# A change to a kernel

A Trainium2 kernel in raw Bass. Each change is traced through the code before it is run; then its result is given, and at the end why.

## The inputs

From the reference program:

~~~python
D_MODEL = 1024
BATCH = 1
SEQ = 1024
DEPTH = 1
PLE_DIM = 256
MLA_HEADS = 8
QK_NOPE = 64
QK_ROPE = 32
V_HEAD = 64
Q_LORA = 384
KV_LORA = 256
ROPE_THETA = 10000.0
Q_BLOCK = 128
SSM_WIDTH = 512
SSM_GROUP = 16
SSM_GROUPS = SSM_WIDTH // SSM_GROUP
SSM_STATE = 64
DT_MIN = 1e-3
DT_MAX = 1e-1
D_FF = 2816
LN_EPS = 1e-5
RMS_EPS = 1e-6
ALPHA = (2.0 * DEPTH) ** 0.25
BETA = (8.0 * DEPTH) ** -0.25
MLA_WIDTH = MLA_HEADS * V_HEAD
SPLIT_POINTS = (Q_LORA,
                Q_LORA + KV_LORA,
                Q_LORA + KV_LORA + QK_ROPE,
                Q_LORA + KV_LORA + QK_ROPE + SSM_WIDTH,
                Q_LORA + KV_LORA + QK_ROPE + SSM_WIDTH + D_MODEL)
IN_COLS = Q_LORA + KV_LORA + QK_ROPE + SSM_WIDTH + 2 * D_MODEL
_first_inputs = first_inputs
_narrow_inputs = first_inputs
CTX_LEN = 256
GRID_W = 64
N_MIXERS = 4
BRANCH_W = D_MODEL // 2
MIX_W = N_MIXERS * BRANCH_W
HEAD_DIM = 64
N_HEADS_A = BRANCH_W // HEAD_DIM
A_CONV = 4
RG_C = 8.0
B_CONV = 3
def setup_inputs(seed=0):
    out = dict(first_inputs(seed))
    for name, value in second_inputs(seed + 1).items():
        if name != "x":
            out[name + "_2"] = value
    return out
def setup_inputs(seed=0):
    import zlib
    import numpy as np
    out = dict(_drawn_inputs(seed))
    spreads = {}
    factors = {'ctx_2': 64.0,
     'c_ctx_2': 64.0,
     'mod_b_2': 8.0,
     'norm_g_2': 8.0,
     'a_wr_2': 64.0,
     'a_br_2': 64.0,
     'a_wi_2': 52.696,
     'a_bi_2': 64.0,
     'a_lam_2': 40.088,
     'b_conv_2': 3.737,
     'c_conv_2': 25.252,
     'c_ln_g_2': 200.0,
     'c_ln_b_2': 200.0,
     'c_pw_2': 7.765,
     'c_pw_b_2': 200.0,
     'd_w_2': 4.682,
     'd_b_2': 200.0,
     'd_scale_2': 31.169,
     'a_conv_2': 8.0}
    for name, (base, spread) in spreads.items():
        noise = np.random.default_rng([zlib.crc32(name.encode()), seed]).standard_normal(out[name].shape)
        drawn = base * np.exp(spread * noise) if base else spread * noise
        out[name] = __import__('jax').numpy.asarray(drawn.astype(out[name].dtype))
    for name, factor in factors.items():
        out[name] = (out[name] * factor).astype(out[name].dtype)
    return out
~~~

## The kernel

This version passes the check below. Parts that the changes do not touch are left out, as marked.

~~~python
import itertools
import numpy as np
import concourse.bass as bass
from concourse import mybir
from concourse.alu_op_type import AluOpType as ALU
F32 = mybir.dt.float32
F32R = mybir.dt.float32r
I32 = mybir.dt.int32
ACT = mybir.ActivationFunctionType
AX = mybir.AxisListType
ALPHA = 2.0 ** 0.25
LN_EPS = 1e-5
# ... lines 13 to 15 left out
NSPLIT, NHS, NTMP = 5, 5, 5
KB = 1024
LNS = ("ln1", "ln2", "ln3", "ln4")
# ... lines 19 to 23 left out
SUMMED = ("ln1", 1), ("ln2", 0), ("ln2", 1), ("ln3", 1), ("ln4", 0)
STATES = (((1, 0), (1, 1)), ((0, 0), (1, 2), (0, 1)), ((1, 3), (0, 2), (1, 4)), ((0, 3), (1, 5), (0, 4)),
          ((1, 6), (0, 5), (1, 7)), ((0, 6), (0, 7)))
# ... lines 27 to 33 stand in the diff
        out.append(("m6", n))
        if n == 2:
            out.append(("down", 0))
        out += [("m5", n), ("m7", n)]
        if 2 < n < 19 and n % 2 == 0:
            out.append(("down", n // 2 - 1))
        if with_mod:
# ... lines 41 to 47 stand in the diff
def hid_slot(f):
    return f % 2 if f < 20 else f - 17
class Signal:
    def __init__(self, sem, step):
        self.sem, self.step, self.n, self.at, self.strict = sem, step, 0, {}, False
    def inc(self, *event):
        self.n += self.step
        self.at[event] = self.n
        return self.sem, self.step
    def same(self, *event):
        self.at[event] = self.n
# ... lines 59 to 63 left out
    def wait_ge(self, *events):
        for sem, value in events:
            if value > self.seen.get(sem.name, 0):
                self.seen[sem.name] = value
                self.do.wait_ge(sem, value)
class Silent:
    def wait_ge(self, *a, **k):
        return self
# ... lines 72 to 74 left out
class Ring:
    def __init__(self, n):
        self.n, self.at, self.ends, self.slot, self.before = n, 0, {}, {}, {}
    def resize(self, n):
        at = self.at % self.n
        self.at, self.n = at if at < n else 0, n
    def restart(self):
        self.at, self.ends = 0, {}
    def take(self, use, *ends):
        i = self.at % self.n
        self.at += 1
        self.slot[use], self.before[use] = i, self.ends.get(i, ())
        self.ends[i] = ends
        return i
    def skip(self):
        self.at += 1
    def free(self, use):
        return [sig(*event) for sig, *event in self.before.get(use, ())]
class Form:
    def __init__(self, kind, loads, piece):
        self.kind, self.loads, self.piece = kind, loads, piece
        self.places, self.before, self.raws = (), [], []
    def column(self):
        return 512 * (self.places[0] % 2) if self.kind != "split" else 0
    def slot(self):
        return self.places[0] // 2
def lay_out(entries):
    forms, order, at, lying, base = [], [0, 1, 2, 3, 4], 0, {}, None
    ring, turn = (), 0
# ... lines 104 to 110 stand in the diff
            ring, turn = [2 * k + i for k in base[:3] for i in range(2)], 0
        if zone == "ring":
# ... lines 113 to 115 left out
        elif zone == "first":
            k = base[len([x for x in entries[:u] if x[1] == "first" and x[2][0] >= loads[0] - 3 and x[2][0] < loads[0]])]
            f.places = (2 * k, 2 * k + 1)
        elif zone == "ahead":
            f.places = (2 * base[4] + piece,)
        elif zone == "turning":
            f.places = (ring[turn % 6],)
            turn += 1
# ... lines 124 to 136 left out
        f.before = sorted({lying[p] for p in f.places if p in lying})
        for p in f.places:
            lying[p] = u
    ends = {}
    for u, f in enumerate(forms):
        for n in f.loads if f.kind not in ("s2", "s4") else ():
            ends[n] = u
    slots, held, earlier = {}, {}, {}
    for u, f in enumerate(forms):
        for n in f.loads:
            if n in slots:
                continue
            some = range(4) if entries[u][1] in ("turning", "ahead") else range(3)
            k = min(some, key=lambda k: (ends[held[k]] if k in held else -1, k))
            slots[n] = k
            if k in held:
                earlier[n] = held[k]
                assert ends[held[k]] < u
# ... lines 155 to 161 stand in the diff
        self.forms, self.taken, self.halved, self.left = forms, 0, 0, set()
        self.limit = len(forms)
    def take(self):
        self.taken += 1
        return self.taken - 1
    def next_half(self):
        while self.halved < self.limit:
            f = self.forms[self.halved]
# ... lines 170 to 176 stand in the diff
    return slice(512 * h, 512 * h + 512)
def group3(out, pairs, first=True, last=True):
# ... lines 179 to 182 left out
def build(nc, t, plan):
    base = -(-nc.sbuf_base // 64) * 64
    forms, raw_slots, raw_earlier, raw_ends = lay_out(plan)
# ... lines 186 to 190 left out
    mm = signal("matmul_done", 1)
    ac = signal("activation_done", 1)
    ve = signal("vector_done", 1)
    po = signal("pool_done", 1)
    w_hi = signal("weight_hi_done", 1)
    w_lo = signal("weight_lo_done", 1)
    def dma(name):
        return signal("dma_" + name, 16)
    def at(name, kb, shape, dt):
        return nc.alloc_sbuf_tensor_at(name, shape, dt, offset=base + int(kb * KB))
    def scratch(name, shape):
        return nc.dram_tensor(name, shape, F32).ap()
    PS = nc.alloc_psum_tensor("PS", [128, 8, 512], F32)
# ... lines 204 to 209 left out
    ident = at("ident", 52, [128, 128], F32)
    ones = at("ones", 52.5, [128, 128], F32)
# ... lines 212 to 214 left out
    X = at("X", 56, [128, 8, 1024], F32)
    XS = at("XS", 88, [128, 2, 8, 1024], F32R)
# ... lines 217 to 223 stand in the diff
    scri = at("scri", 179, [128, 32], I32)
    LAM = at("LAM", 179.125, [128, 3, 32], F32)
# ... lines 226 to 235 left out
    S = at("S", 56, [128, 32, 2, 128], F32)
# ... lines 237 to 280 left out
    CV = at("CV", 152, [128, 4, 1024], F32)
# ... lines 282 to 285 left out
    CNT = at("CNT", 206, [128, 4, 80], F32)
    RW = at("RW", 168, [128, 6, 1024], F32)
# ... lines 288 to 294 stand in the diff
    AB = COLB[:, 152:184]
    MC = COLB[:, 184:312].rearrange("p (g a b) -> p g a b", a=2, b=2)
# ... lines 297 to 303 left out
    sum_at, sum_free, sum_old = {}, {}, {}
    s2_before, s4_before = [], []
# ... lines 306 to 318 stand in the diff
        T1[name] = (u, at(f"T1h_{name}", a, [128, 4, 512], F32R), at(f"T1l_{name}", b, [128, 4, 512], F32R),
                    at(f"T1f_{name}", b, [128, 4, 512], F32))
    def col(name, j=0, n=1):
        o = t["coloff"][name] + j
        return COL[:, o:o + n]
    def blk(u, c, w=128):
        k, o = forms[u].slot(), forms[u].column() + c
        return WS[:, k, 0, o:o + w], WS[:, k, 1, o:o + w]
    def tile_in(n, c=0, w=1024):
        return RAW[:, raw_slots[n], c:c + w] if raw_slots[n] < 3 else RAWX[:, c:c + w]
    def raw(u, c=0, w=1024):
        return tile_in(forms[u].loads[0], c, w)
# ... lines 331 to 343 left out
    def loaded(u):
        return [landed(n) for n in forms[u].loads]
# ... lines 346 to 356 left out
    def bank(*use):
        return PS[:, banks.slot.get(use, 0), :]
# ... lines 359 to 411 left out
    def tensor(e):
# ... lines 413 to 418 left out
        def mms(items):
            for out, l, r, first, last in items:
                done = d.matmul(out, l, r, start=first, stop=last)
            return done
        def trs(items):
            for out, x, idn in items:
                done = d.transpose(out, x, idn)
            return done
        def release(u):
            w.left.add(u)
            mm.same("unit", u)
        def product8(u, h, use, tag, pair=xs_pair, beside=False, within=False):
            if h == 1 and not beside:
                flush()
            e.wait_ge(w_hi(u), w_lo(u), *banks.free(use))
# ... lines 434 to 441 left out
        def product(u, c, n, x_hi, x_lo, h, use, *ready):
            e.wait_ge(w_hi(u), w_lo(u), *banks.free(use), *ready)
            mms(group3(bank(*use), [(blk(u, c + 128 * k), (x_hi[:, k, half(h)], x_lo[:, k, half(h)]))
                                    for k in range(n)])).then_inc(*mm.inc(*use))
        def square_sum(name, h, n, src, width=512):
            use = ("sq", name, h)
            banks.take(use, (ac, "rs", name, h))
            e.wait_ge(ve("ones"), *banks.free(use))
            for k in range(n):
                e.wait_ge(ac("sq", name, h, k))
                mms([(bank(*use)[:, 0:width], ones[:], src(k), k == 0, k == n - 1)]).then_inc(*mm.inc("sq", name, h, k))
        def norm(name, h):
            mean, var = (name, "mean", h), (name, "var", h)
            banks.take(mean, (ve, name, "mean", h))
            e.wait_ge(ve("ones"), ve(name, "sum", 7, h), *banks.free(mean))
            mms([(bank(*mean), ones[:], HELD[:, h, :], True, True)]).then_inc(*mm.inc(*mean))
            banks.take(var, (ac, "rs", name, h))
            yield
            if (name, h) in SUMMED:
                yield
                e.wait_ge(ve(name, "sqs", 7, h), *banks.free(var))
                mms([(bank(*var), ones[:], squares(name, 0, h), True, True)]).then_inc(*mm.inc(name, "var", 7, h))
            else:
                e.wait_ge(*banks.free(var))
                for k in range(8):
# ... lines 467 to 469 left out
                    mms([(bank(*var), ones[:], squares(name, k, h), k == 0, k == 7)]).then_inc(*mm.inc(name, "var", k, h))
# ... lines 471 to 473 left out
        def merge_norm(h):
            mean, var = ("ln2", "mean", h), ("ln2", "var", h)
            banks.take(mean, (ve, "ln2", "mean", h))
            e.wait_ge(ve("ones"), ve("ln2", "sum", 7, h), *banks.free(mean))
            mms([(bank(*mean), ones[:], HELD[:, h, :], True, True)]).then_inc(*mm.inc(*mean))
# ... lines 479 to 481 left out
            mms([(bank(*var), ones[:], squares("ln2", 0, h), True, True)]).then_inc(*mm.inc("ln2", "var", 7, h))
            yield
# ... lines 484 to 503 stand in the diff
            t1, turned_rows = T1[name][0], {"m6": "T2", "m5": "T1", "m7": "T3", "m4": "T4"}
# ... lines 505 to 519 left out
            def m_step(what, n):
                u, use = w.take(), (name, what, n)
                banks.take(use, m_done(*use))
                e.wait_ge(w_hi(u), w_lo(u), *banks.free(use))
                if n == 2 and what in turned_rows:
                    e.wait_ge(ac(name, turned_rows[what], 3), ve(name, turned_rows[what], 3))
                mms(group3(bank(*use), [(blk(u, 128 * k), (rows[what](0, k), rows[what](1, k))) for k in range(4)])).then_inc(
# ... lines 527 to 530 left out
            def down_one(g, m, h, parts):
# ... lines 532 to 534 left out
                for u, _ in parts:
                    e.wait_ge(w_hi(u), w_lo(u))
                for f in fs:
                    e.wait_ge(ac(name, "hs", f, h), ve(name, "hs", f, h))
                mms(group3(bank(*use), [(blk(u, c), (HS[:, hid_slot(f), 0, half(h)], HS[:, hid_slot(f), 1, half(h)]))
# ... lines 540 to 548 left out
            for what, n in steps:
                if what == "down":
                    if n == 0:
# ... lines 552 to 558 stand in the diff
            def last_parts(m):
# ... lines 560 to 567 stand in the diff
                hook()
                if m % 2:
# ... lines 570 to 572 left out
        def latents():
            us = {i: w.take() for i in (1, 2, 0, 3, 4, 5)}
            for n, (i, h) in enumerate(LATENTS):
# ... lines 576 to 579 left out
                e.wait_ge(w_hi(us[i]), w_lo(us[i]), *banks.free(use))
                for k in range(8):
                    if k == 4 and n in (1, 2, 3):
                        hook()
                    e.wait_ge(ac("xs", "ln1", k, h), ve("xs", "ln1", k, h))
# ... lines 585 to 592 left out
        def u_rows():
            us = [w.take() for _ in range(4)]
            for p in range(2):
# ... lines 596 to 598 left out
                for j, u in enumerate(us):
                    e.wait_ge(w_hi(u), w_lo(u))
                    for k in (2 * j, 2 * j + 1):
                        for h in range(2):
                            e.wait_ge(ac("xs", "ln1", k, h), ve("xs", "ln1", k, h))
                    for s in rows:
# ... lines 605 to 610 left out
                        mms(group3(bank("ub", s), pairs, first=j == 0, last=j == 3)).then_inc(*mm.inc("ub", j, s))
# ... lines 612 to 643 left out
        def bt_turn(c):
            for i in range(2):
# ... lines 646 to 648 left out
                trs([(bank(*use)[:, 128 * j:128 * j + 128], BT[:, 4 * c + 2 * i + j // 2, j % 2].rearrange("p s c -> p (s c)"),
                      ident[:]) for j in range(4)]).then_inc(*mm.inc(*use))
# ... lines 651 to 719 left out
        def gate_products():
            parts = state_inputs()
            for i in range(16):
# ... lines 723 to 726 left out
                for h in range(2):
                    use = (("ga", "gb")[i % 2], i // 2, h)
                    banks.take(use, (ac, *use))
                    e.wait_ge(w_hi(u), w_lo(u), *banks.free(use))
# ... lines 731 to 746 left out
        def context_rows():
            for ct in range(4):
                u, use = w.take(), ("vk", ct)
                banks.take(use, (ac, *use))
                e.wait_ge(*loaded(u), ac("cxh", 7), *banks.free(use))
                mms(group(bank(*use)[:, 0:256], [(raw(u, 128 * k, 128), CX[:, k, :]) for k in range(8)])).then_inc(*mm.inc(*use))
                release(u)
        def context_gates():
            for ct in range(4):
                for n in range(2):
                    for q in range(2):
# ... lines 758 to 760 left out
                        mms([(bank(*use)[:, 0:256], GWC[:, ct, 2 * n + q, :], KX[n][:, ct], True, True)]).then_inc(*mm.inc(*use))
# ... lines 762 to 769 left out
        def attention():
# ... lines 771 to 823 left out
            def turn(n):
# ... lines 825 to 901 left out
        def embed():
# ... lines 903 to 905 left out
            for n, (m, h) in enumerate(EMBED):
# ... lines 907 to 917 left out
                e.wait_ge(w_hi(up_), w_lo(up_), ve("pes", 1, h), *banks.free(use2))
                mms(group3(bank(*use2), [(blk(up_, 256 * (m % 4) + 128 * k), pes(k, h)) for k in range(2)])).then_inc(
# ... lines 920 to 931 left out
        def gates(n, ct):
            for s in range(2):
                for q in range(2):
# ... lines 935 to 937 left out
                    mms([(bank(*use), GW[:, 2 * n + q, :], XC[n][:, half(s)], True, True)]).then_inc(*mm.inc(*use))
        def first_planes():
# ... lines 940 to 942 left out
            for h in range(2):
                if h:
                    banks.skip()
                for i, (u, (name, sig, end)) in enumerate(zip(us, names)):
                    use = (name, 0, h)
                    banks.take(use, (sig, end, 0, h))
                    e.wait_ge(w_hi(u), w_lo(u), *banks.free(use))
# ... lines 950 to 959 left out
        def mixer():
            for ct in range(4):
# ... lines 962 to 974 left out
                for h in range(2):
# ... lines 976 to 978 left out
                    mms([(bank(*use), GW[:, 4, :], DV[:, half(h)], True, True)]).then_inc(*mm.inc(*use))
# ... lines 980 to 982 left out
        def c_norm():
            def mean(h):
                use = ("cm", h)
                banks.take(use, (ve, *use))
                e.wait_ge(ve("ones"), ve("cvs", 3, h), *banks.free(use))
                mms([(bank(*use), ones[:], HELD[:, h, :], True, True)]).then_inc(*mm.inc(*use))
            def squared(h):
# ... lines 990 to 992 left out
                mms([(bank(*use), ones[:], tmp("sq", "c", h, 0), True, True)]).then_inc(*mm.inc("sq", "c", h, 3))
# ... lines 994 to 999 left out
        def outputs():
# ... lines 1001 to 1043 left out
            for m in range(4, 8):
# ... lines 1045 to 1048 left out
                e.wait_ge(w_hi(u), w_lo(u), *banks.free(use))
                mms(group3(bank(*use), [(blk(u, c + 128 * k), (AC[:, 0, k, half(1)], AC[:, 1, k, half(1)]))
                                        for k in range(4)], last=False))
                mms(group3(bank(*use), [(blk(us[m // 2], c + 128 * k), xs_pair(k, 1)) for k in range(4)], first=False)).then_inc(
# ... lines 1053 to 1059 left out
            for p in (1, 2):
                for m in range(4):
                    use, u = ("co", m, 1, p), us[m // 2]
                    banks.take(use, (ve, *use))
                    e.wait_ge(w_hi(u), w_lo(u), *banks.free(use))
                    mms(group3(bank(*use)[:, 0:256], [(blk(u, 512 * (m % 2) + 128 * k), (XS[:, 0, k, out_part(p)], XS[:, 1, k, out_part(p)]))
# ... lines 1066 to 1069 left out
        def row_squares(p):
# ... lines 1071 to 1074 left out
            done = mms([(out, ones[:], held_part(p), True, p == 0)])
            if p:
                e.wait_ge(ac("sq", "out", p, 3))
# ... lines 1078 to 1085 stand in the diff
        square_sum("cx", 0, 8, lambda k: tmp("sq", "cx", k // 2)[:, 256 * (k % 2):256 * (k % 2) + 256], width=256)
        glu()
# ... lines 1088 to 1096 left out
        ffn("ln3", "ln2", False)
# ... lines 1098 to 1100 left out
    def scalar(e):
        d, w, side = e.do, Units(forms), iter(())
        def act(out, x, f, bias=0.0, scale=1.0):
            return d.activation(out, x, f, bias=bias, scale=scale)
# ... lines 1105 to 1114 left out
        def halves():
            while (u := w.next_half()) is not None:
                k, o = forms[u].slot(), forms[u].column()
                e.wait_ge(*loaded(u), *summed(u), *[mm("unit", p) for p in forms[u].before])
                act(WS[:, k, 0, o:o + width(u)], source(u), ACT.Copy).then_inc(*w_hi.inc(u))
        def release(*us):
            w.left.update(us)
            halves()
# ... lines 1123 to 1136 left out
        def norm(name, h, dead, to_xs=True):
# ... lines 1138 to 1147 left out
            for k in range(8 if to_xs else 0):
# ... lines 1149 to 1151 left out
                act(XS[:, 0, k, half(h)], X[:, k, half(h)], ACT.Identity, bias=col(name + "_b", k)).then_inc(
# ... lines 1153 to 1156 left out
        def ffn(name, with_mod):
# ... lines 1158 to 1182 left out
            def turned(what, hi, lo):
                for k in range(4):
                    e.wait_ge(ve(name, what + "f", k), *old_rows(name))
# ... lines 1186 to 1200 stand in the diff
                    hook()
                silu(fi, 0)
# ... lines 1203 to 1208 left out
            turned("T2", lambda k: T2[:, 0, k], lambda k: T2f[:, 1, k])
            high(0, 1)
            release(*us[0])
            turned("T4", lambda k: T4[:, 0, k], lambda k: T4f[:, 1, k])
            silu(1, 1)
            high(1, 1)
            release(*us[1])
# ... lines 1216 to 1223 stand in the diff
                        w.take()
                        turned("T1", lambda k: t1h[:, k], lambda k: t1f[:, k])
                        turned("T3", lambda k: XS[:, 0, k, half(1)], lambda k: XSf[:, 1, k, half(1)])
                    for _ in range(4):
                        release(w.take())
                    continue
# ... lines 1230 to 1235 left out
                elif what == "m6":
# ... lines 1237 to 1265 left out
        def latents():
            us = {i: w.take() for i in (1, 2, 0, 3, 4, 5)}
            def copy(n):
                i, h = LATENTS[n]
                e.wait_ge(mm("lat", i, h), mm("ln1", "dn", LAST, 7, 1))
# ... lines 1271 to 1273 left out
            def biased(h):
                for k in range(8):
                    x = X[:, k, half(h)]
                    e.wait_ge(ve("xs", "ln1", k, h), ac("xs", "ln1", k, h))
                    act(x, x, ACT.Identity, bias=col("ln1_b", k)).then_inc(*ac.inc("x1", k, h))
# ... lines 1279 to 1667 left out
        def gates(n, ct):
# ... lines 1669 to 1684 left out
            act(XC[n][:], RG[:], ACT.Identity, bias=ones[:, 0:1], scale=-1.0).then_inc(*ac.inc("gv2", ct, n))
# ... lines 1686 to 1695 left out
        def mixer():
            for ct in range(4):
# ... lines 1698 to 1701 left out
                def first_taps():
                    for n in range(2):
                        e.wait_ge(ac("va", ct, 1), *([ve("y2", ct - 1)] if ct else spilled() + [ve("pad", "va")]))
                        act(XC[n][:], VA[:, 3 * n:3 * n + 1024], ACT.Copy, scale=col("a_conv", 16 * n + ct)).then_inc(
# ... lines 1706 to 1786 left out
        def c_norm():
# ... lines 1788 to 1793 left out
            def scaled(h):
                for k in range(4):
                    x = CV[:, k, half(h)]
                    e.wait_ge(ve("cy", h, k))
                    act(x, x, ACT.Silu, bias=col("c_ln_b", k)).then_inc(*ac.inc("cs", h, k))
# ... lines 1799 to 1811 left out
        def outputs():
# ... lines 1813 to 1839 left out
            def square(m, p, *added, cols=None):
# ... lines 1841 to 1849 left out
                act(X[:, m, c], X[:, m, c], ACT.Copy, scale=col("final_g", m)).then_inc(*ac.inc("fg", m, p))
# ... lines 1851 to 1874 left out
        halves()
# ... lines 1876 to 1882 stand in the diff
        gate_products()
# ... lines 1884 to 1888 left out
        ffn("ln3", False)
# ... lines 1890 to 1892 left out
    def vector(e):
        d, w, side = e.do, Units(forms), iter(())
        x_at = {}
        def tt(out, a, b, op):
            return d.tensor_tensor(out, a, b, op)
# ... lines 1898 to 1901 left out
        def stt(out, a, s, b, op0, op1):
            return d.scalar_tensor_tensor(out=out, in0=a, scalar=s, in1=b, op0=op0, op1=op1)
# ... lines 1904 to 1915 left out
        def sums(u1, u3):
            a11, a12 = (tile_in(u1, 512 * i, 512) for i in range(2))
            a21, a22 = (tile_in(u3, 512 * i, 512) for i in range(2))
            e.wait_ge(landed(u1), landed(u3), *[w_lo(u) for u in sum_free[u1]], *sum_old[u1])
# ... lines 1920 to 1925 left out
        def halves():
            while (u := w.next_half()) is not None:
# ... lines 1928 to 1931 left out
                e.wait_ge(w_hi(u))
                tt(WS[:, k, 1, o:o + width(u)], source(u), WS[:, k, 0, o:o + width(u)].bitcast(F32), ALU.subtract).then_inc(
                    *w_lo.inc(u))
        def release(*us):
            w.left.update(us)
            halves()
        def low(out, x, x_hi):
            return tt(out, x, x_hi.bitcast(F32), ALU.subtract)
# ... lines 1940 to 1950 left out
        def norm(name, h, src, ready, to_xs=True):
# ... lines 1952 to 1968 left out
            def part(k):
# ... lines 1970 to 1972 left out
            for k in range(8):
                x = X[:, k, half(h)]
                e.wait_ge(ve("rs", name, h), ac(name, "sq", 7, h))
                scaled = stt(x, x, col(name + "_g", k), s, ALU.mult, ALU.mult)
                if to_xs:
                    scaled.then_inc(*ve.inc(name, "y", k, h))
                    if k % 4:
                        part(k - 1)
                    if k % 4 == 3:
                        part(k)
                else:
                    scaled.then_inc(*ve.inc(name, "y0", k, h))
# ... lines 1985 to 1997 stand in the diff
            def x_now(k, h):
                return ve(name, "dn", LAST, k, h)
            def times(fi, h):
                use1, use2 = (name, "s1", fi, h), (name, "s2", fi, h)
                e.wait_ge(ac(name, "silu", fi, h), mm(name, "up3", fi, h), *tmps.free(use2))
                stt(tmp(*use2), tmp(*use1), 0.5, bank(name, "up3", fi, h), ALU.mult, ALU.mult).then_inc(*ve.inc(name, "mul", fi, h))
            def low_rows(fi, h, use2):
                e.wait_ge(ac(name, "hs", fi, h), ve(name, "mul", fi, h))
                low(HS[:, hid_slot(fi), 1, half(h)], tmp(*use2), HS[:, hid_slot(fi), 0, half(h)]).then_inc(*ve.inc(name, "hs", fi, h))
# ... lines 2007 to 2034 left out
            def mul(n, h):
                x = tmp(name, "t2" if h else "t1", n)
                e.wait_ge(ac(name, "silu", n, h), ve(name, "c22" if h else "c21", n))
                stt(x, x, 0.5, tmp(name, "t4" if h else "t3", n), ALU.mult, ALU.mult).then_inc(*ve.inc(name, "mul", n, h))
# ... lines 2039 to 2043 left out
            def rows_24():
# ... lines 2045 to 2049 left out
                for k in range(4):
# ... lines 2051 to 2054 left out
                    else:
                        stt(out, x, col(tag + "_b", k + 4), out, ALU.add, ALU.subtract).then_inc(*ve.inc(name, "T2f", k))
                for k in range(4):
# ... lines 2058 to 2061 left out
                    else:
                        stt(out, x, col(tag + "_b", k + 4), T2f[:, 1, k], ALU.add, ALU.subtract).then_inc(*ve.inc(name, "T4f", k))
            def rows_13():
                e.wait_ge(mm(name, "up3", 1, 1), *[mm("unit", p) for p in forms[t1].before])
# ... lines 2066 to 2068 left out
                for k in range(4):
# ... lines 2070 to 2072 left out
                    else:
                        e.wait_ge(ve("db"))
                        stt(out, a, DB[:, k:k + 1], b, ALU.add, ALU.subtract).then_inc(*ve.inc(name, "T3f", k))
# ... lines 2076 to 2086 stand in the diff
                if (m, h) in x_at:
                    e.wait_ge(ve(*x_at[m, h]))
                if g == 0:
                    stt(x, x, ALPHA, bank(*use), ALU.mult, ALU.add).then_inc(*ve.inc(*use))
                elif g == 1 and tag != "x":
                    j = 8 * LNS.index(tag) + m
                    stt(x, bank(*use), AB[:, j:j + 1], x, ALU.add, ALU.add).then_inc(*ve.inc(*use))
# ... lines 2094 to 2107 left out
            for k in range(4):
                turned("T2", k, T2[:, 0, k], T2[:, 1, k], T2f[:, 1, k])
            low_rows(0, 1, (name, "s2", 0, 1))
            release(*us[0])
            for k in range(4):
                turned("T4", k, T4[:, 0, k], T4[:, 1, k], T4f[:, 1, k])
# ... lines 2114 to 2117 left out
            for what, n in product_steps(with_mod):
                for f in late_22:
                    c22(f)
# ... lines 2121 to 2126 stand in the diff
                        w.take()
                        rows_13()
                    for i in range(4):
                        u = w.take()
                        for m in (2 * i, 2 * i + 1):
                            for h in range(2):
                                if n == 0 and i < 2:
                                    if i == 0:
                                        k = 2 * m + h
                                        turned("T1", k, T1[name][1][:, k], t1l[:, k], t1f[:, k])
                                    else:
                                        k = 2 * m + h - 4
                                        turned("T3", k, XS[:, 0, k, half(1)], XS[:, 1, k, half(1)], XSf[:, 1, k, half(1)])
# ... lines 2140 to 2154 left out
                elif what == "m4":
                    c21(n)
                    mul(n, 0)
                elif what == "m3":
# ... lines 2159 to 2164 left out
            for f in late:
                m_low(f, 1)
# ... lines 2167 to 2174 stand in the diff
                down_one(LAST, m, 1)
                norm_add(name, m, 1, X, x_now, held(1))
# ... lines 2177 to 2184 left out
        def latents():
# ... lines 2186 to 2189 left out
            def normal(name, i0, n, h):
                scale = tmp("rs", name, h)
                rstd(name, h, scale)
                for k in range(n):
                    x = LAT[:, i0 + k, half(h)]
                    e.wait_ge(ve("rs", name, h))
                    stt(x, x, col(name + "_norm_g", k), scale, ALU.mult, ALU.mult).then_inc(*ve.inc("lat", name, k, h))
# ... lines 2197 to 2215 left out
        def powers_of(name, out, src, dg, powers, part, shape, negative=False):
# ... lines 2217 to 2220 left out
            tt(out, s_[0], p_[part], ALU.mult).then_inc(*ve.inc(name, part, 0))
            tt(tb, s_[1], p_[1 - part], ALU.mult).then_inc(*ve.inc(name, part, 1))
            e.wait_ge(ve(name, part, 1))
            if negative and part:
                stt(out, out, -1.0, tb, ALU.mult, ALU.subtract).then_inc(*ve.inc(name, part, 2))
            else:
                tt(out, out, tb, ALU.add if part else ALU.subtract).then_inc(*ve.inc(name, part, 2))
            e.wait_ge(ve(name, part, 2))
# ... lines 2229 to 2247 left out
        def direct_tap(c):
            tb = TB[0:16, 0:128].rearrange("p (g k) -> p g k", g=8)
            e.wait_ge(dma("d")("d"))
            tt(tb, ident[0:16, 0:16].unsqueeze(1).to_broadcast([16, 8, 16]),
               DM[0:16, 8 * c:8 * c + 8].unsqueeze(2).to_broadcast([16, 8, 16]), ALU.mult).then_inc(*ve.inc("tpd0", c))
# ... lines 2253 to 2256 left out
        def u_rows():
            us = [w.take() for _ in range(4)]
            e.wait_ge(ve("mt", 5), ve("ssm_end"))
            for v in range(2):
                stt(GC[:, v, :], SC_[:, :, v], 1.0, col("norm_g", 0, 8), ALU.add, ALU.mult).then_inc(*ve.inc("gc", v))
# ... lines 2262 to 2280 left out
        def ssm_steps():
# ... lines 2282 to 2340 left out
            e.wait_ge(ve("ln1", "y", 7, 1), ve("xs", "ln1", 7, 1))
# ... lines 2342 to 2727 left out
        def h_rows(h):
            def part(k):
# ... lines 2730 to 2871 left out
        def mixer():
            for ct in range(4):
# ... lines 2874 to 2898 left out
                cv, taps = CV[:, ct, :], iter(range(31))
# ... lines 2900 to 2948 left out
                for h in range(2):
                    e.wait_ge(mm("dw", ct, h), *tmps.free(("dh", ct, h)))
                    ts(tmp("dh", ct, h), bank("dw", ct, h), col("d_b", ct), col("d_scale", ct), ALU.add, ALU.mult).then_inc(
# ... lines 2952 to 2955 left out
                if ct:
                    for h in range(2):
                        s = HELD[:, h, :]
                        e.wait_ge(ve("cv", ct), ve("cvs", ct - 1, h) if ct > 1 else ve("ln4", "y0", 7, h))
                        tt(s, s if ct > 1 else CV[:, 0, half(h)], CV[:, ct, half(h)], ALU.add).then_inc(*ve.inc("cvs", ct, h))
# ... lines 2961 to 2964 left out
            for h in range(2):
                for k in range(8):
                    e.wait_ge(ac("xs", "ab", k, h))
                    low(XS[:, 1, k, half(h)], ab_row(k, h), XS[:, 0, k, half(h)]).then_inc(*ve.inc("xs", "ab", k, h))
            release(u)
        def c_norm():
            def mean(h):
                e.wait_ge(mm("cm", h))
                ts(HELD[:, h, :], bank("cm", h), 1.0 / 512, None, ALU.mult).then_inc(*ve.inc("cm", h))
            def center(h):
                for k in range(4):
                    x = CV[:, k, half(h)]
                    e.wait_ge(ve("cm", h))
                    tt(x, x, HELD[:, h, :], ALU.subtract).then_inc(*ve.inc("cc", h, k))
# ... lines 2979 to 2983 left out
            def scale(h):
                e.wait_ge(ve("cc", h, 3))
                rstd("c", h, HELD[:, h, :])
                for k in range(4):
                    x = CV[:, k, half(h)]
                    e.wait_ge(ve("rs", "c", h), ac("sq", "c", h, 3))
                    stt(x, x, col("c_ln_g", k), HELD[:, h, :], ALU.mult, ALU.mult).then_inc(*ve.inc("cy", h, k))
            def split(h):
                for k in range(4):
                    e.wait_ge(ac("csh", h, k))
                    low(CVL[:, k, half(h)], CV[:, k, half(h)], CVH[:, k, half(h)]).then_inc(*ve.inc("csl", h, k))
# ... lines 2995 to 3009 left out
        def outputs():
            nonlocal side
            x_in = {}
            def gated_add(use):
# ... lines 3014 to 3016 left out
                stt(x, bank(*use), GATE[:, m, 0:1], x, ALU.mult, ALU.add).then_inc(*ve.inc(*use))
# ... lines 3018 to 3027 left out
            for j in range(2):
                u = w.take()
                for m in (2 * j, 2 * j + 1):
                    for h in range(2):
                        e.wait_ge(mm("cp", m, h), ac("zc", 3, 1), *tmps.free(("cp", m, h)))
                        stt(tmp("cp", m, h), bank("cp", m, h), col("c_pw_b", m), ZC[:, m, half(h)], ALU.add, ALU.mult).then_inc(
# ... lines 3034 to 3036 left out
            for k in range(4):
                e.wait_ge(ac("ac", k))
                low(AC[:, 1, k, :], ACf[:, 1, k, :], AC[:, 0, k, :]).then_inc(*ve.inc("ac", k))
# ... lines 3040 to 3046 left out
            for k in range(4):
                e.wait_ge(ac("cr", k))
                low(XS[:, 1, k, :], XSf[:, 1, k, :], XS[:, 0, k, :]).then_inc(*ve.inc("cr", k))
# ... lines 3050 to 3058 left out
            def add_first(p, m):
                e.wait_ge(ve("cy", min(p, 1), 3), ac("sq", "out", p, m), ac("sq", "out", p, m + 1))
                tt(HELD[:, p, :], tmp("sq", "out", p, m), tmp("sq", "out", p, m + 1), ALU.add).then_inc(*ve.inc("sqs", 1, p))
            def scale_out(p, g):
# ... lines 3063 to 3065 left out
                tt(x, x, r.unsqueeze(1).to_broadcast([128, b - a, r.shape[-1]]), ALU.mult).then_inc(*ve.inc("fin", p, g))
# ... lines 3067 to 3092 left out
            for p in (1, 2):
                for m in range(4):
                    x = X[:, m, out_part(p)]
                    e.wait_ge(mm("co", m, 1, p), ve("do", m, 1))
                    stt(x, bank("co", m, 1, p)[:, 0:256], GATE[:, m, 0:1], x, ALU.mult, ALU.add).then_inc(*ve.inc("co", m, 1, p))
# ... lines 3098 to 3106 left out
        d.memset(ones[:], 1.0).then_inc(*ve.inc("ones"))
        d.memset(EPS[LN_EPS], LN_EPS).then_inc(*ve.inc("eps0"))
        d.memset(EPS[RMS_EPS], RMS_EPS).then_inc(*ve.inc("eps"))
        for h in range(2):
            for k in range(8):
# ... lines 3112 to 3114 left out
                e.wait_ge(ac("xs", "x", k, h), dma(f"x{h}{k // 2}")("x"))
# ... lines 3116 to 3127 stand in the diff
        state_outputs(gate_us)
        glu()
# ... lines 3130 to 3133 left out
        ffn("ln3", "ln2", False, lambda h: ve("ln2", "y", 7, h))
# ... lines 3135 to 3144 left out
    def sync(e):
        d = e.do
        at_unit = 0
        def loads(to):
            nonlocal at_unit
# ... lines 3150 to 3156 stand in the diff
            at_unit = to
        def x_load(h, q):
# ... lines 3159 to 3202 left out
        d.dma_start(ident[:], t["ident"]).then_inc(*dma("const").inc("ident"))
        d.dma_start(COL[:], t["cols"]).then_inc(*dma("const").inc("cols"))
        loads(98)
        e.wait_ge(mm("ln1", "dn", LAST, 7, 1))
# ... lines 3207 to 3327 left out
        e.wait_ge(ve("cv", 3), ve("xc", 1, 3), ve("zam", 3, 1), *spilled())
# ... lines 3329 to 3353 left out
    for count in range(2):
        for program in engines:
            program(Queue(Silent()))
        for s in signals.values():
# ... lines 3358 to 3364 stand in the diff
        @block.sync
# ... lines 3366 to 3388 left out
def ffn_units(w1, w3, w2, mod):
    u1, u3, b2 = by_m(w1), by_m(w3), blocks(w2)
    loads, forms = [], []
    def load(a):
        loads.append(a)
        return len(loads) - 1
    def down(fs):
        b = [b2[f, m] for m in range(8) for f in fs]
        return [np.concatenate(b[8 * j:8 * j + 8], axis=1) for j in range(len(fs))]
# ... lines 3398 to 3403 left out
    for what, n in product_steps(bool(mod)):
        if what in ("m2", "m6") and n not in n3:
            n3[n] = load(u3[n])
        if what == "m1":
            n1[n] = load(u1[n])
            forms.append(("cols", "turning", (n1[n],), 0))
        elif what == "m2":
            forms.append(("cols", "turning", (n1[n],), 1))
        elif what == "m4":
            forms.append(("cols", "turning", (n3[n],), 1))
        elif what == "m7":
            forms.append(("s3", "turning", (n1[n], n3[n]), 0))
        elif what == "m5":
            forms.append(("s1", "turning", (n1[n], n3[n]), 0))
        elif what in ("m6", "m3"):
            forms.append(("s2" if what == "m6" else "s4", "turning", (n1[n], n3[n]), 0))
# ... lines 3420 to 3428 stand in the diff
def cols_of(v):
    return v.reshape(-1, 128).T
def pack(i):
# ... lines 3432 to 3459 left out
    w.append((np.concatenate([uk[k, m] for m in range(4) for k in range(2)], axis=1), "split"))
    w.append((np.concatenate([uv[0], uv[1]], axis=1), "split"))
# ... lines 3462 to 3506 left out
    off, at = {}, 0
# ... lines 3508 to 3510 left out
    cols = np.zeros((128, 384), np.float32)
# ... lines 3512 to 3526 left out
    for a, kind in w:
# ... lines 3528 to 3562 left out
~~~

## The check

Each version is built for the chip and then run in the instruction-level simulator with its race detector on. The run must end, and the outputs must be finite and agree with the reference within bounds. A version can fail by a data race, a semaphore race, a deadlock, NaN or inf, wrong values, a read of memory that it has not written, or a refusal by the build. The simulator fills memory that was never written with NaN and refuses most reads of bytes that still belong to an earlier tile.

## Change 1, to the kernel above

~~~diff
--- before.py
+++ after.py
@@ -27,7 +27,7 @@
 FINISH = ((0, 2), (2, 4), (4, 6), (6, 8)), ((4, 6), (6, 8), (0, 2), (2, 4)), ((4, 6), (6, 8), (0, 2), (2, 4))
 LAST = 9
 def product_steps(with_mod):
-    out, mods = [], 0
+    out, mods, turned = [], 0, 0
     for n in range(2, 22):
         if 2 < n < 21:
             out.append(("m2", n))
@@ -41,7 +41,11 @@
             for _ in range(2 if n in (3, 5, 7, 9) else 1):
                 out.append(("mod", mods))
                 mods += 1
+            turn = ("turn", mods // 4 - 1) if mods // 4 > turned else None
+            turned = mods // 4
         out += [("m1", n + 1) if n < 21 else ("m2", n), ("m4", n), ("m3", n)]
+        if with_mod and turn:
+            out.append(turn)
     return out
 def columns_of(g):
     return range(2 * g, 2 * g + 2) if g < LAST else range(18, 22)
@@ -104,7 +108,7 @@
     for u, (kind, zone, loads, piece) in enumerate(entries):
         f = Form(kind, loads, piece)
         forms.append(f)
-        if kind == "raw":
+        if kind in ("raw", "vec"):
             continue
         if zone == "first" and base is None:
             base = [order[(at + i) % 5] for i in range(5)]
@@ -155,7 +159,7 @@
             held[k] = n
     assert list(slots) == sorted(slots)
     for u, f in enumerate(forms):
-        f.raws = [ends[earlier[n]] for n in f.loads if n in earlier and forms[ends[earlier[n]]].kind == "raw"]
+        f.raws = [ends[earlier[n]] for n in f.loads if n in earlier and forms[ends[earlier[n]]].kind in ("raw", "vec")]
     return forms, slots, earlier, ends
 class Units:
     def __init__(self, forms):
@@ -170,7 +174,7 @@
             if not all(u in self.left for u in f.before + f.raws):
                 return None
             self.halved += 1
-            if f.kind not in ("raw", "hold"):
+            if f.kind not in ("raw", "vec", "hold"):
                 return self.halved - 1
         return None
 def half(h):
@@ -217,7 +221,6 @@
     XSf = at("XSf", 88, [128, 2, 8, 1024], F32)
     TMP = at("TMP", 192, [128, NTMP, 512], F32)
     HELD = at("HELD", 202, [128, 2, 512], F32)
-    CVS = at("CVS", 206, [128, 8, 4], F32R)
     HS = at("HS", 152, [128, NHS, 2, 1024], F32R)
     LAT = at("LAT", 152, [128, 6, 1024], F32)
     scr = at("scr", 176, [128, 24, 32], F32)
@@ -288,7 +291,6 @@
     ZC = at("ZC", 60, [128, 4, 1024], F32)
     AC = at("AC", 152, [128, 2, 4, 1024], F32R)
     ACf = at("ACf", 152, [128, 2, 4, 1024], F32)
-    CHI, CLO = CVS[:, :, 0:2], CVS[:, :, 2:4]
     cvec, STAT, GL = COLB[:, 0:16].rearrange("p (k v) -> p k v", v=2), COLB[:, 32:64], COLB[:, 64:96]
     GC = COLB[:, 96:136].rearrange("p (a k) -> p a k", k=8)
     HST = COLB[:, 136:152].rearrange("p (c n) -> p c n", n=2)
@@ -306,13 +308,13 @@
     for u, f in enumerate(forms):
         if f.kind == "s2":
             pieces = {forms[v].piece: v for v in range(u - 12, u + 12) if forms[v].kind == "cols" and forms[v].loads == (f.loads[0],)}
-            sum_at[min(u, pieces[1])] = f.loads
+            sum_at[u] = f.loads
             sum_free[f.loads[0]] = [pieces[0], *s2_before, *s4_before]
             sum_old[f.loads[0]] = [mm("wo", 2, 1)] if u > len(forms) // 2 else []
             s2_before = [u]
         elif f.kind == "s4":
             s4_before = [u]
-    banks, tmps, misc = Ring(7), Ring(NTMP), Ring(2)
+    banks, tmps, misc = Ring(8), Ring(NTMP), Ring(2)
     T1 = {}
     for name, u in zip(("ln1", "ln3"), [u for u, f in enumerate(forms) if f.kind == "hold"]):
         a, b = 4 * forms[u].places[0], 4 * forms[u].places[2]
@@ -484,20 +486,12 @@
         def mod_turn(m):
             use = ("mt", m)
             banks.take(use, (ve, "mt", m))
-            e.wait_ge(ac("mod", m), dma("const")("cols"), *banks.free(use))
-            trs([(bank(*use)[:, 4 * j:4 * j + 4], HELD[0:4, m % 2, 128 * j:128 * j + 128], ident[0:4, 0:4])
-                 for j in range(4)]).then_inc(*mm.inc(*use))
-        def mod_unit(n):
-            m, q = divmod(n, 4)
-            if q == 0 and m:
-                mod_turn(m - 1)
-                e.wait_ge(ac("mod", m - 1))
-            us = [w.take(), w.take()]
-            e.wait_ge(w_hi(us[1]), w_lo(us[1]), ac("cvs"), ve("cvs"))
-            mms([(PS[0:4, 7, :], CVS[:, 2 * q + k, :], blk(us[k], 0, 512)[r], q + k + r == 0, q + k + r == 5)
-                 for k in range(2) for r in range(2)]).then_inc(*mm.inc("mod", n))
-            for u in us:
-                release(u)
+            e.wait_ge(ve("mv", 4 * m + 3), ve("ones"), *banks.free(use))
+            for j in range(4):
+                for v in range(2):
+                    done = d.matmul(bank(*use)[:, 2 * j + v:2 * j + v + 1], HELD[:, v, 128 * j:128 * j + 128], ones[:, 0:1],
+                                    start=True, stop=True)
+            done.then_inc(*mm.inc(*use))
         def ffn(name, tag, with_mod):
             nonlocal side
             rows, steps = t_rows(name), product_steps(with_mod)
@@ -552,7 +546,9 @@
                         w.take()
                     down_pair(n)
                 elif what == "mod":
-                    mod_unit(n)
+                    release(w.take())
+                elif what == "turn":
+                    mod_turn(n)
                 else:
                     m_step(what, n)
             us = [w.take() for _ in range(4)]
@@ -560,8 +556,6 @@
                 return [(us[m // 2], 512 * (m % 2) + 128 * q) for q in range(4)]
             for m in range(8):
                 down_one(LAST, m, 0, last_parts(m))
-                if m == 1 and with_mod:
-                    mod_turn(5)
             side = norm(name, 0)
             for m in range(8):
                 down_one(LAST, m, 1, last_parts(m))
@@ -1078,8 +1072,6 @@
                 done = mms([(out, ones[:], tmp("sq", "out", p, 3)[:, 0:256], False, True)])
             done.then_inc(*mm.inc("sq", "out", p, 7))
         ffn("ln1", "x", True)
-        banks.resize(8)
-        banks.ends[7] = ((ac, "mod", 5),)
         latents()
         u_rows()
         gate_products()
@@ -1186,15 +1178,6 @@
                     if what == "T1":
                         e.wait_ge(*[mm("unit", p) for p in forms[t1].before])
                     act(hi(k), lo(k), ACT.Copy).then_inc(*ac.inc(name, what, k))
-            def mod_unit(n):
-                m, q = divmod(n, 4)
-                us = [w.take(), w.take()]
-                if q == 3:
-                    e.wait_ge(mm("mod", n))
-                    if m > 1:
-                        e.wait_ge(mm("mt", m - 2))
-                    act(HELD[0:4, m % 2, :], PS[0:4, 7, :], ACT.Copy).then_inc(*ac.inc("mod", m))
-                release(*us)
             us = {fi: (w.take(), w.take()) for fi in (0, 1)}
             for fi in (0, 1):
                 for _ in range(2):
@@ -1216,8 +1199,10 @@
             tmps.skip()
             late = []
             for what, n in product_steps(with_mod):
+                if what == "turn":
+                    continue
                 if what == "mod":
-                    mod_unit(n)
+                    release(w.take())
                     continue
                 if what == "down":
                     if n == 0:
@@ -1876,7 +1861,6 @@
         e.wait_ge(dma("const")("cols"))
         act(cvec, col("cvec", 0, 16).rearrange("p (k v) -> p k v", v=2), ACT.Silu).then_inc(*ac.inc("cv"))
         e.wait_ge(ac("cv"))
-        act(CHI, cvec, ACT.Copy).then_inc(*ac.inc("cvs"))
         ffn("ln1", True)
         latents()
         u_rows()
@@ -1985,13 +1969,26 @@
                 x_at[k, h] = (name, "y", k, h)
                 if k % 4 == 3:
                     yield
+        def mod_unit(n):
+            m, q = divmod(n, 4)
+            u = w.take()
+            e.wait_ge(*loaded(u), ac("cv"))
+            for k in range(2):
+                for v in range(2):
+                    x, c = HELD[:, v, :], cvec[:, 2 * q + k, v:v + 1]
+                    if q + k == 0:
+                        d.tensor_scalar(x, raw(u, 512 * k, 512), c, None, ALU.mult).then_inc(*ve.inc("ms", n, k, v))
+                    else:
+                        e.wait_ge(ve("ms", n, 0, v) if k else ve("ms", n - 1, 1, v))
+                        stt(x, raw(u, 512 * k, 512), c, x, ALU.mult, ALU.add).then_inc(*ve.inc("ms", n, k, v))
+            ve.same("mv", n)
+            ve.same("vec", u)
+            release(u)
         def mod_turn(m):
             e.wait_ge(mm("mt", m), dma("const")("cols"))
-            part = bank("mt", m)[:, 0:16].rearrange("p (a r v) -> p a r v", a=4, r=2)
             out = MOD[:, 4 * m:4 * m + 4, :]
-            tt(out, part[:, :, 0], col("mod_b", 4 * m, 4).unsqueeze(2).to_broadcast([128, 4, 2]), ALU.add).then_inc(*ve.inc("mt0", m))
-            e.wait_ge(ve("mt0", m))
-            tt(out, out, part[:, :, 1], ALU.add).then_inc(*ve.inc("mt", m))
+            tt(out, bank("mt", m)[:, 0:8].rearrange("p (a v) -> p a v", v=2),
+               col("mod_b", 4 * m, 4).unsqueeze(2).to_broadcast([128, 4, 2]), ALU.add).then_inc(*ve.inc("mt", m))
         def ffn(name, tag, with_mod, held):
             nonlocal side
             t1, _, t1l, t1f = T1[name]
@@ -2076,11 +2073,6 @@
             def turned(what, k, hi, lo, f):
                 e.wait_ge(ac(name, what, k), *([ve(name, "T4f", k)] if what == "T2" else ()))
                 low(lo, f, hi).then_inc(*ve.inc(name, what, k))
-            def mod_unit(n):
-                m, q = divmod(n, 4)
-                if q == 0 and m:
-                    mod_turn(m - 1)
-                release(w.take(), w.take())
             def down_one(g, m, h):
                 x, use = X[:, m, half(h)], (name, "dn", g, m, h)
                 e.wait_ge(mm(*use))
@@ -2121,6 +2113,9 @@
                 late_22 = []
                 if what == "mod":
                     mod_unit(n)
+                    continue
+                if what == "turn":
+                    mod_turn(n)
                     continue
                 if what == "down":
                     if n == 0:
@@ -2167,8 +2162,6 @@
             us = [w.take() for _ in range(4)]
             for m in range(8):
                 down_one(LAST, m, 0)
-                if m == 1 and with_mod:
-                    mod_turn(5)
                 norm_add(name, m, 0, X, x_now, held(0))
             side = norm(name, 0, X, x_now)
             for m in range(8):
@@ -3116,12 +3109,10 @@
                 low(XS[:, 1, k, half(h)], X[:, k, half(h)], XS[:, 0, k, half(h)]).then_inc(*ve.inc("xs", "x", k, h))
         w.limit = len(forms)
         halves()
-        e.wait_ge(ac("cvs"))
-        low(CLO, cvec, CHI).then_inc(*ve.inc("cvs"))
         e.wait_ge(dma("const")("cols"))
         ts(AB, col("ln1_b", 0, 32), ALPHA, None, ALU.mult).then_inc(*ve.inc("ab"))
         tt(DB, col("ln2_b", 4, 4), col("ln2_b", 0, 4), ALU.subtract).then_inc(*ve.inc("db"))
-        ffn("ln1", "x", True, lambda h: mm("mt", 4 + h))
+        ffn("ln1", "x", True, lambda h: mm("mt", 5))
         latents()
         gate_us = u_rows()
         ssm_scan(gate_us)
@@ -3150,7 +3141,7 @@
             for n in range(at_unit, to):
                 if n in raw_earlier:
                     u = raw_ends[raw_earlier[n]]
-                    e.wait_ge(mm("unit", u) if forms[u].kind == "raw" else w_lo(u))
+                    e.wait_ge(mm("unit", u) if forms[u].kind == "raw" else ve("vec", u) if forms[u].kind == "vec" else w_lo(u))
                 if raw_slots[n] == 3 and n > 100:
                     e.wait_ge(mm("wo", 2, 1))
                 d.dma_start(tile_in(n), t["W"][n]).then_inc(*dma(f"unit{raw_slots[n]}").inc(n))
@@ -3358,7 +3349,7 @@
             s.n = 0
         for ring in (banks, tmps, misc):
             ring.restart()
-        banks.n = 7
+        banks.n = 8
     for s in signals.values():
         s.strict = True
     with nc.Block() as block:
@@ -3420,9 +3411,11 @@
         else:
             if what == "down" and n == 0:
                 forms.append(("hold", "hold", (), 0))
-            for a in (down(columns_of(n)) if what == "down" else [mod[n]]):
+            for a in down(columns_of(n)) if what == "down" else ():
                 k = load(a)
                 forms += [("cols", "turning", (k,), 0), ("cols", "turning", (k,), 1)]
+            if what == "mod":
+                forms.append(("vec", "turning", (load(mod[n]),), 0))
     for j, a in enumerate(down(columns_of(LAST))):
         forms.append(("split", "last", (load(a),), j))
     return [(loads, forms)]
~~~

### Trace

1. Hunks in order.
 - `product_steps`: adds `turned`, and a `("turn", g)` entry after m3 of the step whose mods cross a multiple of 4.
 - `lay_out`, `f.raws`, `next_half`: a new kind "vec" is handled like "raw" (no WS place, not halved).
 - CVS, CHI, CLO removed; `ac("cvs")`, `ve("cvs")` and their waits go.
 - `sum_at` is keyed by `u` alone; `banks` becomes `Ring(8)`, and the later resize and `banks.ends[7]` go.
 - Tensor: `mod_unit` goes; `mod_turn` becomes eight matmuls with HELD as stationary operand and a ones column moving.
 - Scalar: `mod_unit` goes; "mod" only releases, "turn" is skipped.
 - Vector: a new `mod_unit` accumulates into `HELD[:, v, :]`; `mod_turn` reads 8 bank columns; the `held` lambda becomes `mm("mt", 5)`.
 - Sync waits `ve("vec", u)` before reusing a vec tile. `ffn_units` emits one "vec" unit per mod.

2. Removed names. The waits on `ac("cvs")`, `ve("cvs")` stood in the old tensor `mod_unit` and before `low(CLO, ...)`; both go. `ac("mod", m)` was waited on in the old tensor `mod_turn` and `mod_unit`, and in `banks.ends[7]`; all go. `cvec` is still produced with `ac.inc("cv")`, and the new vector unit waits `ac("cv")`. `PS[0:4, 7, :]` has no user left in the printed lines, so ring slot 7 is free. These close.

3. Do the five programs agree on entries? Tensor: "mod" does `release(w.take())`, "turn" does not take. Scalar: one take for "mod", none for "turn". Vector: one take in `mod_unit`, none in `mod_turn`. `ffn_units`: "turn" reaches the `else`, where `down(...) if what == "down" else ()` is empty and `what == "mod"` is false, so no unit. Counts match. With `with_mod` false, `with_mod and turn` stops before the unset `turn`. Closed.

4. Operands of the new work. `tensor_scalar` and `stt` read a 512-wide tile slice, a `[128, 1]` scalar `cvec[:, 2 * q + k, v:v + 1]` (index at most 7) and HELD, all SBUF and fp32. The matmuls are fp32, K = 128, M = 128, one column; each has `start=True, stop=True`, clearing the bank's written-bits but not its data, as the Trainium skill says of PSUM. No later matmul there accumulates, so all eight columns keep their sums. The reader takes `[:, 0:8]` as (a, v), matching `2 * j + v`. Legal.

5. Chain within one group. For m = 0: unit 0 writes HELD with k = 0; k = 1 waits `ve("ms", 0, 0, v)`; unit 1, k = 0, waits `ve("ms", 0, 1, v)`; unit 3 ends at `mv 3`, set by `ve.same("mv", n)` after the last increment. Tensor `mod_turn(0)` waits `ve("mv", 3)`. The accumulation is ordered. The first write of a group, `q + k == 0`, has no wait besides `loaded(u)` and `ac("cv")`.

6. Question: what keeps that first write behind the previous group's matmuls, which read both HELD rows? The candidate is vector's `mod_turn(n)`, which waits `mm("mt", m)`. It helps only if "turn" precedes the next group's first mod. Running `product_steps(True)`, with two mods for n in (3, 5, 7, 9):
 - n=2: mod 0, total 1. n=3: mods 1, 2, total 3. n=4: mod 3, total 4; turn 0 at the end of the step.
 - n=5: mods 4, 5, total 6. n=6: mod 6, total 7.
 - n=7: mods 7 and 8, total 9. 9 // 4 = 2 > 1, so turn = ("turn", 1), appended after m1(8), m4(7), m3(7).
 - n=8: mod 9, total 10. n=9: mods 10, 11, total 12; turn 2. n=10 to 21: one each, up to 24, with turns 3, 4, 5 after mods 15, 19, 23.
 Groups 0 and 2 to 5 close exactly at a step's end. Group 1 does not: mod 8 (m = 2, q = 0) lies ahead of turn 1.

7. Following step 7 on vector. `mod_unit(7)` finishes group 1 in HELD. `mod_unit(8)` comes next: for k = 0 and v = 0, 1 it does `d.tensor_scalar(x, raw(u, 0, 512), c, None, ALU.mult)` into the same `HELD[:, v, :]`. Its waits are the tile and `cv`, with no `mm` event. Then follow m1, m4 and m3 work, and only then `mod_turn(1)` with `mm("mt", 1)`.
 On tensor: m1(8), m4(7), m3(7), then `mod_turn(1)`, whose wait is `ve("mv", 7)`, a value reached before mod 8 writes. Its matmuls read `HELD[:, v, 128 * j:128 * j + 128]`. Nothing makes the write wait for the read.

8. Could the reverse order hold, so that it is no race but only wrong data? Tensor would need a wait on a vector event after mod 8's write. `banks.free` for mt 1 with eight slots: the takes before it are m3(7), m4(7), m1(8), m7, m5, m6, m2 of step 7, then m3(6); the slot comes from m3(6), and step 7, being odd, has no "down". The bodies of `m_done` and `c22` calls are partly left out, but `late_22` is drained at the next entry, ahead of the mods. `w_lo` of m3(7): its WS place is six turning units back, that of m2(7); "vec" takes no place. Where vector releases m2(7) is left out, so this edge is not fully seen; the printed waits give none after mod 8. Even if such an edge existed, mt 1 would read group 2's partial data and MOD columns 4 to 7 would be wrong.

9. Other places, briefly. The end: `held` waits `mm("mt", 5)`, after the last turn, before the norm writes HELD; ordered. Tile reuse: sync waits `ve("vec", u)`, set after the last read; ordered. Deadlock on turn: tensor's mt 1 needs only `mv 7` and an old bank, and vector's turn waits for mt 1 later; no cycle. `sum_at[u]` moves a sum from the m2 piece to the s2 unit; its consumers are left out, and nothing printed reads it earlier.

10. Weighing. The overwrite of HELD by mod 8 ahead of turn 1's matmuls is present on every schedule, as an unordered write against a tensor read. The forecast is that the race detector meets it first; the alternative is wrong MOD values if an unseen edge orders the write before the read.

Verdict before the run: it fails with a data race (chance of passing: 4 in 100).

### Result

The version failed with a data race.

~~~text
RaceCondition: Single-core race (core 0)
WRITE(HELD_67) without proper synchronization with prior op READ(HELD_67) which is PE instruction #1005, but this WRITE is only synchronized with PE instructions through #968.
Prior Instruction I-2441 :  PE Matmult wait:S[vector_done]>=230 out=[dt.float32@PS_set+2048:[[4096, 128], [1, 1]]] in=[dt.float32@ones_59_set:[[128, 128], [1, 1]], dt.float32@HELD_67_set:[[1024, 128], [1, 128]]] start_tensor_calc=True stop_tensor_calc=True tile_size=(128, 128) tile_position=(0, 0) 
Current Instruction I-21916 : DVE TensorScalarPtr wait:S[dma_unit0]>=144 out=[dt.float32@HELD_67_set:[[1024, 128], [1, 512]]] in=[dt.float32@RAW_50_set:[[3072, 128], [1, 512]], dt.float32@COLB_62_set:[[320, 128], [1, 1]]] op0=AluOpType.mult reverse0=False op1=AluOpType.bypass reverse1=False apply_transpose=False is_tensor_scalar_addr=False is_scalar_tensor_tensor=False is_tensor_tensor_scan=False negate_second_output=False  update:S[vector_done]++1
~~~

## Trying a fix

Step 6 found it and step 7 gives the order: DVE `TensorScalarPtr` (I-21916) is mod 8's first write of `HELD`, and PE #1005 (I-2441) is a turn 1 read. DVE is synchronized only through PE #968. A repair must let group 1 close at a step's end. Doubling at 8 instead of 7 gives running totals 8, 10, 12. Every group then closes before its turn.

~~~diff
--- before.py
+++ after.py
@@ -39,5 +39,5 @@
             out.append(("down", n // 2 - 1))
         if with_mod:
-            for _ in range(2 if n in (3, 5, 7, 9) else 1):
+            for _ in range(2 if n in (3, 5, 8, 9) else 1):
                 out.append(("mod", mods))
                 mods += 1
~~~

Mod 8 now follows turn 1, and vector's `mod_turn(1)` waits `mm("mt", 1)` before it. All turns keep their steps, the total stays 24, and bank and `TMP` takes do not move. The new risk is step 8, where two mods follow a "down": the four tile slots are refilled in another order, though each earlier tile still ends first. The moved `sum_at` and the new bank sharing may hide another fault in left-out lines, so the chance stays moderate. Chance of passing: 76 in 100.

The patched version passed the check.

The pass confirms the reordering: group 1 ends with mod 7 in step 7, turn 1 follows, and mod 8 comes after it, in step 8. The try's "must" is too strong: what is needed, with both groups in the same rows of `HELD`, is that turn 1's matmuls come before mod 8's first write. Closing the group at a step's end is one way; placing the turn's entry between mod 7 and mod 8 would also order them (not run). The patch cures the fault with no added wait and keeps the whole change. It gives up the double step at 7, so step 8 carries a "down" and two mods. The build and run also clear the tile-slot and `sum_at` risks for the check, though the patched version was not run on a chip. No other printed place needs mending.

## Why change 1 failed

The deciding rule comes from the code: a group's first write into `HELD` must be ordered after the previous group's matmuls that read it. The write has no such wait of its own, so here the order rests on vector's `mod_turn` of the previous group, with its wait for `mm("mt", m)`, coming before it. Before the change, sums went to `PS[0:4, 7, :]`, `mod_turn(m - 1)` ran at `q == 0`, and scalar's copy into `HELD[0:4, m % 2, :]` waited for the sums by `mm("mod", n)` and, for m > 1, for the last read of that row by `mm("mt", m - 2)`. A chip could read wrong sums (not run): the Trainium skill's architecture page calls unsynchronised access to one memory a real hazard.

The trace in hindsight. The forecast was right, by the true cause. Steps 6 and 7 decided it: the running totals hold on a recount, and the first write waits for no `mm` event. Step 9 holds where it says "tensor's mt 1 needs only `mv 7` and an old bank": the line also lists `ve("ones")`, but that is an earlier count of the same `vector_done` semaphore, so `mv 7` covers it. Step 8 rested on left-out lines (`m_done`, `c22`, where vector releases m2(7)); the result settles that doubt, since the message gives the read as the prior operation and the write as the unordered one, so no edge made the read wait for the write. Step 9 left the consumers of `sum_at[u]` open; the patched version keeps that line and passed, so the check accepts it. No second fault showed.

To carry over. When a per-group accumulator moves from a dedicated bank into a shared buffer and its read-out becomes a separate scheduled entry, list the emitted steps with running totals and check that each group's first write is ordered after the previous group's read-out, by a wait of its own or by one that the same engine has passed earlier.
